# A change to a kernel

A Trainium2 kernel in raw Bass. Each change is traced through the code before it is run; then its result is given, and at the end why.

## The inputs

From the reference program:

~~~python
D_MODEL = 1024
BATCH = 1
SEQ = 256
DEPTH = 1
HEAD_DIM = 64
RWKV_HEADS = 6
RWKV_W = RWKV_HEADS * HEAD_DIM
D_DECAY_LORA = 64
D_AAA_LORA = 64
D_GATE_LORA = 128
RWKV_SPLITS = (RWKV_W, RWKV_W, RWKV_W, D_DECAY_LORA, D_AAA_LORA, D_GATE_LORA)
RWKV_COLS = sum(RWKV_SPLITS)
GN_EPS = 64e-5
NSA_Q_HEADS = 6
NSA_KV_GROUPS = 2
NSA_Q_PER_KV = NSA_Q_HEADS // NSA_KV_GROUPS
NSA_W = NSA_Q_HEADS * HEAD_DIM
NSA_KV_W = NSA_KV_GROUPS * HEAD_DIM
NSA_N_BRANCH = 3
NSA_SPLITS = (NSA_W,) + (NSA_KV_W,) * 6 + (NSA_Q_HEADS * NSA_N_BRANCH,)
NSA_COLS = sum(NSA_SPLITS)
CMP_LEN = 32
CMP_STRIDE = 16
CMP_HIDDEN = 128
SEL_LEN = 64
SEL_TOPK = 16
WINDOW = 512
Q_BLOCK = 64
FORCED_BONUS = 1e3
NEG_INF = -1e30
S5_GROUPS = 16
S5_CH = 16
S5_W = S5_GROUPS * S5_CH
S5_STATE = 64
DT_MIN = 0.001
DT_MAX = 0.1
D_MIX = RWKV_W + NSA_W + S5_W
N_IN = RWKV_COLS + NSA_COLS + S5_W
D_FF = 2816
CONV_W = 3
PLE_DIM = 256
NORM_EPS = 1e-6
DEPTH_2 = 2
N_POOL_LAYERS = DEPTH_2 // 2
ATTN_BLOCK = 128
def setup_inputs(seed=0):
    out = dict(first_inputs(seed))
    for name, value in second_inputs(seed + 1).items():
        if name != "x":
            out[name + "_2"] = value
    return out
def setup_inputs(seed=0):
    import zlib
    import numpy as np
    out = dict(_drawn_inputs(seed))
    spreads = {}
    factors = {'post_mix_norm': 3.738,
     'pre_ffn_norm': 3.498,
     'post_ffn_norm': 4.765,
     'rw_k_k': 7.73,
     'rw_k_a': 4.228,
     'rw_gn_w': 4.828,
     'rw_gn_b': 4.522,
     'cmp_pe_k': 64.0,
     'cmp_pe_v': 8.0,
     's5_lam_re': 64.0,
     's5_lam_im': 25.6,
     's5_log_dt': 26.544,
     's5_b_re': 36.896,
     's5_b_im': 35.752,
     's5_c_re': 36.808,
     's5_c_im': 36.28,
     'conv_b': 3.578,
     'ple_norm': 8.0,
     'ada_b_2': 3.27,
     'norm1_g_2': 7.089,
     'norm2_g_2': 4.892,
     'pool_scale_2': 3.654,
     'kv_norm_g_2': 8.0,
     'kv_ada_b_2': 8.0,
     'ffn_conv_b_2': 8.0}
    for name, (base, spread) in spreads.items():
        noise = np.random.default_rng([zlib.crc32(name.encode()), seed]).standard_normal(out[name].shape)
        drawn = base * np.exp(spread * noise) if base else spread * noise
        out[name] = __import__('jax').numpy.asarray(drawn.astype(out[name].dtype))
    for name, factor in factors.items():
        out[name] = (out[name] * factor).astype(out[name].dtype)
    return out
~~~

## The kernel

This version passes the check below. Parts that the changes do not touch are left out, as marked.

~~~python
import itertools
import math
from contextlib import ExitStack
import concourse.bass as bass
from concourse import mybir
F32 = mybir.dt.float32
F32R = mybir.dt.float32r
ALU = mybir.AluOpType
ACT = mybir.ActivationFunctionType
AX = mybir.AxisListType
P = 128
T = 256
D = 1024
KT = D // P
FF = 2816
FT = FF // P
HD = 64
BANKS = 8
SLOTS = 6
SLOT = 2048
# ... lines 21 to 50 left out
    def settle(self):
        for signal, value in self.open.values():
            self.eng.wait_ge(signal, value)
        self.open = {}
def two_block_kernel(nc, a, out):
    ctx = ExitStack()
    with ctx:
        sems = {}
        def sem(name):
            if name not in sems:
                sems[name] = ctx.enter_context(nc.semaphore(name))
            return sems[name]
# ... lines 63 to 102 left out
        HN, ARENA0, ARENA = SLOTS * SLOT, SLOTS * SLOT + 2 * KT * T, 27520
        def place(name, off, dtype, *dims):
            with ExitStack() as brief:
                if off:
                    brief.enter_context(nc.sbuf_tensor(name + "_offset", [P, off], F32))
                flat = brief.enter_context(nc.sbuf_tensor(name, [P, math.prod(dims)], dtype))
            return shaped(flat, *dims)
        ring = place("ring", 0, F32, SLOTS, SLOT)
        ring_lo = place("ring_lo", 0, F32R, SLOTS, SLOT)
# ... lines 112 to 117 stand in the diff
            n = math.prod(dims)
            assert off + n <= ARENA, (off, dims)
            flat = arena[:, off:off + n]
            return flat if len(dims) == 1 else shaped(flat, *dims)
        def parts(name, off, *dims):
            assert off + math.prod(dims) <= ARENA
            return place(name, ARENA0 + off, F32R, *dims)
# ... lines 125 to 169 left out
        TM = [[at(M0 + 768 * i, 2, 3, P) for i in range(6)] + [at(M0 + 15360 + 768 * i, 2, 3, P) for i in range(3)],
              [at(o, 2, 3, P) for o in (2816, 3584, 4352, 5664, 6432, M0 + 17664, M0 + 18432)] +
              [place("hn_a", HN, F32, 2, 3, P), place("hn_b", HN + KT * T, F32, 2, 3, P)]]
# ... lines 173 to 175 left out
        AM = [at(M0 + 10752, 3, 2, P), place("am_1", HN + KT * T, F32, 3, 2, P)]
        AU = [at(M0 + 11520, 3, 2, P), at(1536, 3, 2, P)]
        EB, HB = at(M0, 4, 3, P), at(M0 + 1536, 4, 3, P)
        ST = at(2816, 7, 3, P)
        Pend = at(5632, 3, 8)
        assert M0 + 17664 <= ARENA
        HI0 = ARENA - HI_SLOTS * SLOT
# ... lines 183 to 188 stand in the diff
        assert 13312 + FT * T <= HI0
        ct = at(5632, 2, 2, T)
        eT = at(8192, KT, T)
        eb, sqb, yb = at(6656, KT, T), at(8704, KT, T), at(10752, KT, T)
        pu = at(10240, KT, T)
# ... lines 194 to 201 left out
        hn2_lo, hn2_hi = parts("hn2_lo", 14400, KT, T), parts("hn2_hi", 16448, KT, T)
# ... lines 203 to 252 left out
        def mc(layer, which, i):
            j = 48 * layer + 8 * which + i
            return mod[:, j:j + 1]
        def kmaj(w, c0, c1, k0=0, k1=KT):
            return w.rearrange("(k p) n -> p k n", p=P)[:, k0:k1, c0:c1]
# ... lines 258 to 292 left out
        for f in range(3):
            for i in range(11):
                for x, nm in enumerate(("ug", "uu")):
                    chunk_src[nm, f, i] = k256(ffn_up[f], 11 * x + i)
                    split.add((nm, f, i))
            for m in range(4):
                for i in range(3):
                    chunk_src["down", f, m, i] = k256(ffn_down[f], m, 8 * i, min(8 * i + 8, FT))
# ... lines 301 to 333 left out
        def given_back(job):
# ... lines 335 to 344 left out
            if job[0] == "ug" and job[1] == 0:
                return sem("act_split"), job[2] + 1
            if job[0] == "uu" and job[1] > 0:
                return sem("act_split"), FT * job[1] + job[2] + 1
            if job[0] == "pg":
                return sem("h_ready"), 2 * KT + job[1] + 1
            if job[0] == "pp":
                return sem("x_split"), KT * 5 + job[1] + 1
# ... lines 353 to 358 stand in the diff
        for name, src in vecs:
            r, n, k = row0[name], src.shape[0], 0
            while k < n:
                m = min(n - k, P - (r + k) % P)
                pieces.append((r + k, m, src[k:k + m, :]))
# ... lines 364 to 372 left out
        conv_base = [0, 2 * FT, 3 * FT]
# ... lines 374 to 384 left out
        def _(pe):
# ... lines 386 to 408 left out
            def opened(job):
                bank = next_bank()
                numbered(job, bank)
                return banks[:, bank, :]
# ... lines 413 to 427 left out
            def chunk(key):
                if key not in begun:
                    in_turn(key)
                    begun.add(key)
                    if key == early[0]:
                        pe.wait_ge(sem("early_hi"), 1)
                    elif key in early:
                        pe.wait_ge(sem("early_lo"), early.index(key))
                    elif key in split:
                        pe.wait_ge(sem("lo_ready"), split_no[key] + 1)
                    else:
                        pe.wait_ge(*chunk_landed[key])
                used_at[key] = job_no[current[0]]
                chunk_used[key] = (psum_ready, used_at[key] + 1)
                if key in split or key in early:
                    k, n = KT if key in early else chunk_src[key][0].shape[1], 0
                    n = chunk_flat(key)[0].shape[1] // k
                    return [shaped(part, k, n) for part in chunk_flat(key)[1:]]
                return chunk_view(key)
            def copied(job):
                pe.wait_ge(*freed(job))
            def mm(o, l, r, start=True, stop=True, **k):
                return nc.tensor.matmul(o, l, r, start=start, stop=stop, **k)
            def close(ins, jobs=1):
                ins.then_inc(psum_ready, jobs)
# ... lines 453 to 459 left out
            def tile(job, key, c0, rhs, part=0, kts=KT, m=P, first=None, n=T):
                b = opened(job)
                w = chunk(key)[part]
                for k in range(kts):
                    if first:
                        first(k)
                    l = w[:, k, c0:c0 + m]
                    last = mm(b[0:m, 0:n], l, rhs[:, k, :], start=(k == 0), stop=(k == kts - 1))
                close(last)
            def three_passes(o, w, x, start, stop):
                (w_lo, w_hi), (x_lo, x_hi) = w, x
# ... lines 471 to 476 stand in the diff
                for k in range(KT):
                    last = three_passes(b[0:m, 0:T], [v[:, k, c0:c0 + m] for v in w], [v[:, k, :] for v in x],
                                        k == 0, k == KT - 1)
                close(last)
            def split_rows(job, outs, key, x):
                b = opened(job)
                w = chunk(key)
                for cols_, cut in outs:
                    for k in range(KT):
                        last = three_passes(b[:, cols_], [v[:, k, cut] for v in x], [v[:, k, :] for v in w],
# ... lines 487 to 491 left out
            def first_tiles(rnd, jobs, x, ks=tuple(range(KT)), ms=None, norm=None, idle=0):
                low, high = x
# ... lines 494 to 496 left out
                for job, key, c0 in jobs:
                    b = opened(job)[:, 0:T]
                    todo.append((b, [v[:, :, c0:c0 + P] for v in chunk(key)]))
                steadied(todo[0][0], idle)
                for n, k in enumerate(ks):
                    pe.wait_ge(sem("x_high"), KT * (rnd + 1) + n + 1)
                    for b, (w_lo, w_hi) in todo:
                        mm(b, w_hi[:, k, :], high[:, k, :], start=(n == 0), stop=False)
                        mm(b, w_lo[:, k, :], high[:, k, :], start=False, stop=False)
                for t, (b, (_, w_hi)) in enumerate(todo):
                    for n, k in enumerate(ks):
# ... lines 508 to 513 left out
                        last = mm(b, w_hi[:, k, :], low[:, k, :], start=False, stop=(n == KT - 1))
                    close(last, 2 if ms is not None and t == len(todo) - 1 else 1)
            def mean_square_of(i, b, sq, ks):
                for k in ks:
# ... lines 518 to 525 left out
                    for s in range(2):
                        last = mm(b[:, s:s + 1], sq[:, k, s * P:s * P + P], ones_mean[:, 0:1],
                                  start=(k == s == 0), stop=(k == KT - 1 or i == 2), skip_group_check=True)
# ... lines 529 to 542 left out
            def projection(rnd, name, key, x, ms=None, ks=tuple(range(KT)), idle=0):
                tiles = [((name, m), (key, m // 2), 128 * (m % 2)) for m in range(8)]
                first_tiles(rnd, tiles[:4], x, ks, ms[0] if ms else None, idle=idle)
                for t in tiles[4:7]:
                    split_tile(*t, x)
                if ms is None:
                    split_tile(*tiles[7], x)
                    return
                last_tile(tiles[7][0], tiles[7][1], x, ms)
            def last_tile(job, key, x, ms):
# ... lines 553 to 556 left out
                w = chunk(key)
                for k in range(KT):
                    last = three_passes(b[:, 0:T], [v[:, k, 128:256] for v in w], [v[:, k, :] for v in x],
# ... lines 560 to 569 left out
            def ada(n=1):
                for _ in range(n):
                    if ada_left:
# ... lines 573 to 582 left out
                        for k in range(KT):
                            key = ("ada", i, k // 4)
                            w = chunk(key)[0]
# ... lines 586 to 588 left out
                            last = mm(banks[q:q + 32, ADA_BANK, :], x, w[:, k % 4, :],
                                      start=(first and k < 4), stop=(final and k >= 4), tile_position=(0, q),
                                      skip_group_check=True)
# ... lines 592 to 614 left out
            xz = (hn_lo, hn_hi)
            zt = [(("rw", i) if i < 11 else ("q", i - 11), ("in", i // 2), 128 * (i % 2)) for i in range(14)]
            todo = []
            for job, key, c0 in zt[:2]:
                b = opened(job)[:, 0:T]
                todo.append((b, [v[:, :, c0:c0 + P] for v in chunk(key)]))
            for k in range(KT):
                pe.wait_ge(sem("x_high"), k + 1)
                for b, (_, w_hi) in todo:
                    mm(b, w_hi[:, k, :], hn_hi[:, k, :], start=(k == 0), stop=False)
            for k in range(KT):
                pe.wait_ge(sem("x_split"), k + 1)
                for b, (_, w_hi) in todo:
                    mm(b, w_hi[:, k, :], hn_lo[:, k, :], start=False, stop=False)
            pe.wait_ge(sem("first_lo"), 1)
            for b, (w_lo, _) in todo:
                for k in range(KT):
                    last = mm(b, w_lo[:, k, :], hn_hi[:, k, :], start=False, stop=(k == KT - 1))
# ... lines 633 to 703 left out
            def compressed_scores():
# ... lines 705 to 707 left out
                for s in range(2):
                    halves = [opened(("cs", s, x)) for x in range(2)]
# ... lines 710 to 818 left out
            def gram(name, s):
                lw, rw = {"N": (7, 6), "L": (6, 7), "MT": (8, 6), "Rb": (7, 9), "Rk": (8, 9)}[name]
                cut = slice(s * P, s * P + P)
                halves = [(opened((name, s, p)), slice(64 * p, 64 * p + 64)) for p in range(2)]
# ... lines 823 to 900 left out
            def outputs(s):
# ... lines 902 to 904 left out
                for c in range(3):
                    for p in range(2):
                        last = mm(b[64 * p:64 * p + 64, c * P:c * P + P], AU[s][:, c, 1, p * HD:p * HD + HD],
                                  KEEP[s][1][:, p, c, :], start=(c == 0), stop=False, skip_group_check=True)
                for c in range(3):
                    for p in range(2):
                        last = mm(b[64 * p:64 * p + 64, c * P:c * P + P], tok4[s][:, 3, c, p * HD:p * HD + HD],
                                  KEEP[s][2][:, p, c, :], start=False, stop=False, skip_group_check=True)
                copied(("st", 3 if s == 0 else 6))
                copied(("rt", s))
                for q in range(max(1, 4 * s), 4 * s + 4):
                    for c in range(3):
                        o = c * P + 32 * (q % 4)
                        last = mm(b[:, o:o + 32], ST[:, q - 1, c, :], W[9][:, c, 32 * q:32 * q + 32],
                                  start=False, stop=(q == 4 * s + 3), skip_group_check=True)
# ... lines 920 to 1001 left out
            projection(0, "out", "out", (hn_lo, hn_hi), (1, sqb), (3, 4, 5, 6, 7, 0, 1, 2))
# ... lines 1003 to 1010 left out
            def ffn(f, first, ms):
                tiles = [((nm, f, 2 * i + x), (nm, f, i), 128 * x) for i in range(FT // 2) for nm in ("ug", "uu")
                         for x in range(2)]
                begin = 4 if f else 3
                first_tiles(first, tiles[:begin], (hn_lo, hn_hi), norm=None if f else (2, sqb), idle=8 if f else 0)
                if f == 0:
                    for bank in kept:
                        held.remove(bank)
                    turn_of[0] = kept[0]
# ... lines 1020 to 1026 stand in the diff
                        pe.wait_ge(sem("eb_sum"), 1)
                        for s in range(2):
                            last = mm(b[:, s:s + 1], hn[:, 0, s * P:s * P + P], ones_mean[:, 0:1], start=(s == 0),
                                      skip_group_check=True)
                        close(last)
# ... lines 1032 to 1035 left out
                    outs = [opened(("down", f, 2 * m + i)) for i in range(2)]
# ... lines 1037 to 1040 left out
                    for c in range(3):
                        key = ("down", f, m, c)
                        w = chunk(key)
                        n = chunk_src[key][0].shape[1]
                        for i in range(2):
                            for k in range(n):
# ... lines 1047 to 1054 stand in the diff
                            current_job = current[0]
                            for x in range(2):
                                for s in range(2):
                                    last_banks[s, x] = opened(("fin", s, x))
                            current[0] = current_job
# ... lines 1060 to 1081 left out
            projection(2, "pg", "pleg", (hn_lo, hn_hi), (5, sqb), idle=13)
            def grouped(gq):
                for i in range(2):
                    copied(("pi", 2 * gq + i))
                for s in range(2):
                    b = opened(("pv", gq, s))
                    w = chunk(("pgrp", 0))[0]
# ... lines 1089 to 1092 left out
            def pooled(gq):
                for m in (2 * gq, 2 * gq + 1):
# ... lines 1095 to 1100 left out
                    mm(b[:, 0:BAND0], pv[:, 0, m * P:m * P + P], bands[:, gq, 0:BAND0], stop=False, skip_group_check=True)
                    close(mm(b[:, P:T], pv[:, 1, m * P:m * P + P], bands[:, gq, BAND0:BAND0 + P], start=False,
                             skip_group_check=True))
            tiles = [(("pi", m), ("pin", m // 2), 128 * (m % 2)) for m in range(8)]
            first_tiles(3, tiles[:4], (hn_lo, hn_hi), idle=9)
            split_tile(*tiles[4], (hn_lo, hn_hi))
            pe.wait_ge(sem("bands_ready"), 1)
            grouped(0)
            split_tile(*tiles[5], (hn_lo, hn_hi))
            grouped(1)
            pooled(0)
            split_tile(*tiles[6], (hn_lo, hn_hi))
            pooled(1)
            grouped(2)
            split_tile(*tiles[7], (hn_lo, hn_hi))
# ... lines 1116 to 1120 left out
            def keys(c, br, i):
                key, off = (("kv", 4 * br), 128 * i) if c == 0 else (("kv", 4 * br + c, i), 0)
                split_tile(("dk", c, br, i), key, off, (hn_lo, hn_hi))
            def queries(c, br, i):
                key, off = (("dq", 4 * br), 128 * i) if c == 0 else (("dq", 4 * br + c, i), 0)
                split_tile(("dq", c, br, i), key, off, (hn2_lo, hn2_hi))
            def values(c, br, s):
                b = opened(("dv", c, br, s))
                w = chunk(("kv", 12 + 4 * br + c))
                for k in range(KT):
                    last = three_passes(b[:, 0:T], [v[:, k, s * P:s * P + P] for v in (hn_lo, hn_hi)],
# ... lines 1132 to 1170 left out
            def dil_values(i):
# ... lines 1172 to 1181 left out
                for kt in range(s + 1):
                    for br in range(3):
                        for x in range(2):
                            col_ = HD * (2 * (hp % 2) + x)
                            last = mm(b[64 * x:64 * x + 64, 0:P], dv[:, c % 2, kt, br, col_:col_ + HD],
                                      dpt[s][x][:, 3 * kt + br, :], start=(kt == br == 0), stop=(kt == s and br == 2),
                                      skip_group_check=True)
                pe.wait_ge(sem("dil_rec"), i + 1)
                for x in range(2):
                    last = mm(b[64 * x:64 * x + 64, P:2 * P], dst[:, i % 4, 2, x:x + 1].broadcast_to([P, HD]), ident[:, :],
                              skip_group_check=True)
                close(last)
            first_tiles(6, [(("dk", 0, br, i), ("kv", 4 * br), 128 * i) for br in range(2) for i in range(2)],
                        (hn_lo, hn_hi), idle=8)
# ... lines 1196 to 1206 left out
            def out_passes(m, bank, ks):
                w = chunk(("do", m // 2))
                cut = slice(128 * (m % 2), 128 * (m % 2) + 128)
                for k in ks:
                    last = three_passes(banks[:, bank, 0:T], [v[:, k, cut] for v in w], (hn_lo[:, k, :], hn_hi[:, k, :]),
# ... lines 1212 to 1250 left out
            def take(job):
                eng.wait_ge(psum_ready, job_no[job] + 1)
                return bank_of(job)
# ... lines 1254 to 1303 left out
        def _(pool):
# ... lines 1305 to 1336 left out
            raw, low, high = chunk_flat(early[0])
            pool.wait_ge(sem("early_hi"), 1)
            led.emit(g.tensor_tensor(low, raw, high.bitcast(F32), ALU.subtract), sem("first_lo"))
# ... lines 1340 to 1421 left out
            def low_parts(keys):
                for key in keys:
                    raw, low, high = chunk_flat(key)
                    pool.wait_ge(sem("hi_ready"), split_no[key] + 1)
                    led.emit(g.tensor_tensor(low, raw, high.bitcast(F32), ALU.subtract), sem("lo_ready"))
# ... lines 1427 to 1441 left out
            for n, (l, sc, gn) in enumerate(((0, 1, cols("norm1", 8)), (0, 4, cols("norm2", 8)), (2, 1, cols("kv_norm", 8)),
                                             (1, 1, cols("norm1", 8, 8)))):
                c0 = 48 * l + 8 * sc
# ... lines 1445 to 1457 left out
        def _(dve):
# ... lines 1459 to 1479 left out
            def take(job):
                modulation_before(job)
                return take0(job)
# ... lines 1483 to 1485 left out
            def tt(o, x, y, op, signal=None, value=None):
                led.emit(v.tensor_tensor(o, x, y, op), signal, value)
# ... lines 1488 to 1490 left out
            def stt(o, x, s, y, op0, op1, signal=None, value=None):
                led.emit(v.scalar_tensor_tensor(out=o, in0=x, scalar=s, in1=y, op0=op0, op1=op1), signal, value)
# ... lines 1493 to 1497 left out
            def low_part(n, low, x, high):
                dve.wait_ge(sem("x_high"), KT + n + 1)
                tt(low, x, high.bitcast(F32), SUB, sem("x_split"))
# ... lines 1501 to 1523 left out
            def scaled_parts(i, gain, rnd, high, low, signal, shift=None, slots=None):
                wide, x = slots or norm_scale(i)
                n = len(x)
                for step in range(KT + n - 1):
# ... lines 1528 to 1532 left out
                    if step >= n - 1:
# ... lines 1534 to 1536 left out
                        if shift is None:
                            tt(low[:, k, :], y, high[:, k, :].bitcast(F32), SUB, sem("x_split"))
# ... lines 1539 to 1547 left out
            def early_low(c):
                raw, low, high = chunk_flat(early[c])
                dve.wait_ge(sem("early_hi"), c + 1)
                tt(low, raw, high.bitcast(F32), SUB, sem("early_lo"))
# ... lines 1552 to 1557 left out
            scaled_parts(0, lambda k: first_gain[:, k:k + 1], -1, hn_hi, hn_lo, sem("x_scaled"),
# ... lines 1559 to 1762 left out
            for i in range(3, 12):
# ... lines 1764 to 1804 left out
                elif i == 9:
# ... lines 1806 to 1812 left out
                    for c in range(3):
                        stt(W[5][:, c, :], rr[:, c, :], col("r_k", c), kk_[:, c, :], MUL, MUL,
                            sem("bonus_in") if c == 2 else None)
                    tt(W[7], W[4], W[3], MUL)
                    stt(W[6].rearrange("p a b -> p (a b)"), W[4].rearrange("p a b -> p (a b)"), -1.0,
# ... lines 1818 to 1865 left out
            for k in range(3, 8):
                low_part(k - 3, hn_lo[:, k, :], hn[:, k, :], hn_hi[:, k, :])
# ... lines 1868 to 1873 left out
            def block(q):
                s, r = q // 4, q % 4
                b = three(take(("H", s, r)))
                for c in range(3):
                    o = ST[:, 0, c, :] if q == 0 else HB[:, r, c, :]
                    stt(o, b[:, c, :], Pend[:, c, q:q + 1], head_ones[:, :], MUL, MUL,
# ... lines 1880 to 1890 left out
            def state(q):
                b = three(take(("st", q)))
                for c in range(3):
                    stt(ST[:, q, c, :], b[:, c, :], Pend[:, c, q:q + 1], HB[:, q % 4, c, :], MUL, ADD,
# ... lines 1895 to 1921 left out
            for c in range(3):
                stt(gw[c], zs[:, c, :], col("gn_w", c), gw[c], MUL, MUL)
            settle()
            for c in range(3):
                stt(gw[c], gw[c], col("gn_b", c), W[11][:, c, :], ADD, ADD)
# ... lines 1927 to 1929 left out
            for c in range(3):
                low_part(5 + c, hn_lo[:, c, :], gw[c], hn_hi[:, c, :])
            def add_normed_split(i, gain, y, rnd, high, low, next_gain=None):
                wide, x = norm_scale(i)
                scaled = []
                for k in range(KT + 2):
                    if k < KT:
                        if k >= 3:
                            dve.wait_ge(sem("x_split"), KT * (rnd + 1) + k - 2)
                        stt(x[k % 3], y[:, k, :], col(gain, k), wide, MUL, MUL)
# ... lines 1940 to 1943 left out
                    if k >= 2:
                        dve.wait_ge(sem("h_copied"), KT * (rnd - 1) + k - 1)
                        if next_gain is None:
                            tt(low[:, k - 2, :], x[(k - 2) % 3], high[:, k - 2, :].bitcast(F32), SUB, sem("x_split"))
                        else:
                            stt(low[:, k - 2, :], x[(k - 2) % 3], col(next_gain, k - 2), high[:, k - 2, :].bitcast(F32),
                                MUL, SUB, sem("x_split"))
            def ffn(f):
                W0, B0, n = (row0["conv_w"], row0["conv_b"], 44) if f == 0 else \
# ... lines 1953 to 1960 stand in the diff
                    else:
                        placed(("uu", f, j))
                    other, y = ct[:, u, 1 if f == 0 else 0, :], in_psum(j)
                    tt(act_hi[:, j, :], other, y, MUL)
                    tt(y, other, y, MUL, sem("act_ready"))
                def act_low(j):
                    dve.wait_ge(sem("act_ready"), FT * f + j + 1)
                    tt(act_lo[:, j, :], in_psum(j), act_hi[:, j, :].bitcast(F32), SUB, sem("act_split"))
# ... lines 1969 to 1974 stand in the diff
                            act_low(between)
                    dve.wait_ge(sem("conv_own"), conv_base[f] + (4 * (j // 2) + 2 * x + j % 2 if f == 0 else j) + 1)
                    t = ct[:, j % 2, x, :]
                    w = W0 + 22 * x + j
                    stt(t[:, 1:T], b[:, 0:T - 1], par[:, w + n:w + n + 1], t[:, 1:T], MUL, ADD)
# ... lines 1980 to 1983 left out
                    stt(t[:, 2:T], b[:, 0:T - 2], par[:, w:w + 1], t[:, 2:T], MUL, ADD,
# ... lines 1985 to 1987 left out
                for j in range(0, FT, 2):
# ... lines 1989 to 1997 left out
                    product(j + 1)
                    if f == j == 0:
                        modulation_before(("uu", 0, 2))
                act_low(FT - 1)
# ... lines 2002 to 2007 stand in the diff
            def modulated(i, n, rnd, low, high, shift, **k):
                return scaled_parts(i, lambda k: gsc[:, 8 * n + k:8 * n + k + 1], rnd, high, low, sem("x_scaled"), shift, **k)
            for k in range(1, 6):
                add_square(1, k, sqb)
            add_normed_split(1, "post_mix", yb, 1, hn_hi, hn_lo, "pre_ffn")
# ... lines 2013 to 2032 left out
            for k in range(KT):
                stt(eb[:, k, :], eb[:, k, :], col("ple_norm", k), wide, MUL, MUL, sem("eb_scaled"))
            for k in range(1, 6):
                add_square(3, k, sqb)
            add_normed_split(3, "post_ffn", yb, 2, hn_hi, hn_lo)
            dve.wait_ge(sem("h_copied"), 2 * KT)
            settle()
            gated = []
            for m in range(KT + 1):
                if m < KT:
                    dve.wait_ge(sem("pg_act"), m + 1)
                    g = bank_of(("pg", m))[:, 0:T]
                    stt(g, g, 1.0, eb[:, m, :], ADD, MUL)
                    gated.append((g, led.count["dve_own"]))
                if m:
                    g, n = gated[m - 1]
                    own_done(n)
                    stt(h[:, m - 1, :], g, 0.5, h[:, m - 1, :], MUL, ADD, sem("h_ready"))
# ... lines 2051 to 2053 left out
            modulated(5, 0, 3, hn_lo, hn_hi, 0)
# ... lines 2055 to 2070 left out
            for m in range(8):
                b = take(("po", m))
                stt(h[:, m, :], b[:, 0:T], mc(0, 2, m), h[:, m, :], MUL, ADD, *freed(("po", m)))
# ... lines 2074 to 2076 left out
            modulated(6, 1, 5, hn_lo, hn_hi, 24)
            ffn(1)
            settle()
            wide, _ = modulated(7, 2, 6, hn_lo, hn_hi, 96)
# ... lines 2081 to 2083 left out
            def dil_bias(i):
# ... lines 2085 to 2088 left out
                for job, brs in (("da", (0, 1)), ("db", (2,))) if s else (("da", (0, 1, 2)),):
                    for x in range(2):
                        b = take((job, i, x))
                        for n, br in enumerate(brs):
                            stt(dsc[s][:, x, br * nk:br * nk + nk], bdist[:, br, s, 0:nk],
# ... lines 2094 to 2129 left out
            for m in (6, 7):
                low_part(64 + m, hn_lo[:, m, :], attn[:, m, :], hn_hi[:, m, :])
            for m in range(8):
                b = take(("dw", m))
                stt(h[:, m, :], b[:, 0:T], mc(1, 2, m), h[:, m, :], MUL, ADD, *freed(("dw", m)))
# ... lines 2135 to 2137 left out
            modulated(8, 4, 9, hn_lo, hn_hi, 72)
# ... lines 2139 to 2148 left out
        def _(act_):
# ... lines 2150 to 2153 left out
            def af(o, x, func=ACT.Identity, signal=None, value=None, **k):
                led.emit(nc.scalar.activation(o, x, func, **k), signal, value)
            def sums_before(job):
                while sum_jobs and job_no[sum_jobs[0]] < job_no[job]:
                    aj = sum_jobs.pop(0)
                    af(late_sums if aj[1] else sums, take0(aj), ACT.Identity, *freed(aj))
# ... lines 2160 to 2162 left out
            def reach(job, limit=99):
                sums_before(job)
                while high_done[0] < len(split_order) and limit:
# ... lines 2166 to 2181 left out
                    raw, _, high = chunk_flat(key)
                    af(high, raw, ACT.Identity, sem("hi_ready"))
                    high_done[0] += 1
            def take(job):
                reach(job)
                return take0(job)
# ... lines 2188 to 2190 left out
            def high_part(x_hi, x, **k):
                af(x_hi, x, ACT.Identity, sem("x_high"), **k)
# ... lines 2193 to 2221 left out
            def early_high(c):
# ... lines 2223 to 2225 left out
                raw, _, high = chunk_flat(early[c])
                af(high, raw, ACT.Identity, sem("early_hi"))
# ... lines 2228 to 2240 left out
            def rw(i):
                b = take(("rw", i))
                af(zs[:, i, :], b[:, 0:T], ACT.Identity, sem("shift_own"), scale=omm(i))
# ... lines 2244 to 2246 left out
            def vtok_(s):
                b = take(("vtok", s))
                af(vtok[:, s, :], b[:, 0:T], ACT.Identity, *freed(("vtok", s)))
            def kc_(i):
                b = take(("kc", i))
                for g in range(2):
                    group = b[64 * g:64 * g + 64, :]
                    af(kcs[0:64, 2 * i + g, :], group[:, 0:T])
                    af(kcs[64:128, 2 * i + g, 0:T - 1], group[:, 1:T], ACT.Identity,
                       *(freed(("kc", i)) if g else (None, None)))
            def kd_(i):
                b = take(("kd", i))
                for g in range(2):
                    for x in range(2):
                        af(kd[64 * x:64 * x + 64, 2 * i + g, :], b[64 * g:64 * g + 64, 0:T], ACT.Identity,
                           *(freed(("kd", i)) if g == x == 1 else (None, None)))
            def u_(i):
                b = take(("u", i))
                af(uT[:, i, :], b[:, 0:T], ACT.Identity, *freed(("u", i)))
# ... lines 2266 to 2282 left out
            for i in range(4):
                q = slice(32 * i, 32 * i + NCMP)
                af(chid[q, :], b[q, 0:P], ACT.Identity, *(freed(("cmq",)) if i == 3 else (None, None)))
# ... lines 2286 to 2290 left out
            af(kcT[:, :, :], shaped(b[:, 0:30], 2, NCMP), ACT.Identity, *freed(("kcT",)))
# ... lines 2292 to 2303 left out
            def nsa_copy(i):
# ... lines 2305 to 2308 left out
                af(npt[:, u].rearrange("p (a b) c -> p a b c", a=2)[:, :, 0:s + 1, :],
                   shaped(b, 2, 2, P)[:, :, 0:s + 1, :], ACT.Identity, *freed(("np", i)))
            nsa_exp(0)
            for i in range(12):
# ... lines 2313 to 2329 left out
                elif i == 7:
# ... lines 2331 to 2333 left out
                    for c in range(3):
                        b = take(("gp", c))
                        af(W[10][:, c, :], b[:, 0:T], ACT.Identity, *freed(("gp", c)))
# ... lines 2337 to 2345 left out
            for c in range(3):
                b = take(("oT", c))
                high_part(hn_hi[:, 3 + c, :], b[:, 0:T])
                af(hn[:, 3 + c, :], b[:, 0:T], ACT.Identity, *freed(("oT", c)))
# ... lines 2350 to 2352 left out
            for s in range(2):
                for p in range(2):
                    act_.wait_ge(sem("tri_first"), 2 * s + p + 1)
                    b = take(("L", s, p))
                    af(TM[s][3][:, p], shaped(b[:, 0:384], 3, P), ACT.Identity, *freed(("L", s, p)))
            def tokens_out(s, xs):
                for x in xs:
                    b = take(("tk", s, x))
                    o = AM[s][:, :, 0, :] if x == 0 else tok4[s][:, x]
                    af(o, shaped(b[:, 0:384], 3, P), ACT.Identity, *freed(("tk", s, x)))
            for name, _l, _r, add, dst_ in INV:
                if add is None:
                    for s in range(2):
                        b = take((name, s, 1))
                        af(tmat(s, dst_)[:, 1], shaped(b[:, 0:384], 3, P), ACT.Identity, *freed((name, s, 1)))
                if name in ("Y1", "Ya"):
                    tokens_out(0, (0, 1) if name == "Y1" else (2, 3))
            def solved(s):
                b = take(("au", s, 1))
                af(AU[s][:, :, :, HD:P], shaped(b[:, 0:384], 3, 2, HD), ACT.Identity, *freed(("au", s, 1)))
            def outputs(s):
                b = take(("ol", s))
                af(zs[:, 0:3, s * P:s * P + P], shaped(b[:, 0:384], 3, P), ACT.Identity, *freed(("ol", s)))
# ... lines 2376 to 2381 left out
            def ple(m):
                b = take0(("pl", m))
                af(eb[:, m, :], b[:, 0:T], ACT.Identity, *freed(("pl", m)))
            for c in range(3):
                af(zs[:, 3 + c, :], take0(("gm", c))[:, 0:T], ACT.Square, sem("gn_sq"))
            for c in range(3):
                af(zs[:, c, :], bank_of(("gm", c))[:, 0:T], ACT.Identity, *freed(("gm", c)))
# ... lines 2389 to 2397 left out
            def out_squares(i, jobs, y, k0=0):
                sqrt_table()
                for k, job in enumerate(jobs, k0):
# ... lines 2401 to 2403 left out
                    af(y[:, k, :], b[:, 0:T], ACT.Identity, *freed(job))
            def modulate(i, n, high, sh, slots=None):
                high_parts(i, n, high, lambda k: mod[:, sh + k:sh + k + 1], slots)
            def ffn(f):
                W0, B0, n = (row0["conv_w"], row0["conv_b"], 44) if f == 0 else \
                    (row0["fconv_w"] + 66 * (f - 1), row0["fconv_b"] + 22 * (f - 1), 22)
                def own(x, j):
                    if f == 0:
                        if j or x:
                            reach((("ug", "uu")[x], f, j))
                        act_.wait_ge(sem("normed"), 4 * (j // 2) + 2 * x + j % 2 + 1)
# ... lines 2415 to 2420 stand in the diff
                    af(ct[:, j % 2, x, :], b[:, 0:T], ACT.Identity, sem("conv_own"), scale=par[:, w:w + 1],
                       bias=par[:, bc:bc + 1])
                def gated(j):
                    if f or j:
                        reach(("uu", f, j))
                    t = ct[:, j % 2, 0, :]
                    if f == 0:
                        act_.wait_ge(sem("conv_done"), j + 1)
                        af(bank_of(("ug", f, j))[:, T:2 * T], t, ACT.Gelu_apprx_tanh, sem("gate_act"))
# ... lines 2430 to 2442 stand in the diff
            root(1)
            ple(2)
            x = norm_slots(1)
            for k in range(KT):
                if k == 0:
# ... lines 2448 to 2451 left out
                af(h[:, k, :], x[k % 3], ACT.Identity, sem("h_copied"))
# ... lines 2453 to 2456 left out
            af(wide_sb, take0(("wd", 2))[:, 0:T], ACT.Identity, *freed(("wd", 2)))
            ffn(0)
            act_.wait_ge(psum_ready, job_no["uu", 0, FT - 1] + 1)
# ... lines 2460 to 2466 left out
            for k in range(KT):
                act_.wait_ge(sem("h_ready"), 8 + k + 1)
                high_part(hn_hi[:, k, :], x[k % 3])
                af(h[:, k, :], x[k % 3], ACT.Identity, sem("h_copied"))
# ... lines 2471 to 2484 left out
            def pool_in(m):
                b = take(("pi", m))
                af(pu[:, m, :], b[:, 0:T], ACT.Identity, *freed(("pi", m)))
            def grouped(gq):
                b = take(("pv", gq, 0))
                af(pv[:, 0, gq * T:gq * T + T], b[:, 0:T], ACT.Identity, *freed(("pv", gq, 0)))
            def pooled(m):
                b = take(("pp", m))
                high_part(eT_hi[:, m, :], b[:, 0:T], scale=col("pool_scale", m))
                af(b[:, T:2 * T], b[:, 0:T], ACT.Identity, sem("pp_scaled"), scale=col("pool_scale", m))
# ... lines 2495 to 2520 left out
            def keys_out(c, br, i):
                b = take(("dk", c, br, i))
                af(dk[:, c % 2, 2 * br + i, :], b[:, 0:T], ACT.Identity, *freed(("dk", c, br, i)))
            def values_out(c, br, s):
                b = take(("dv", c, br, s))
                af(dv[:, c % 2, s, br, :], b[:, 0:T], ACT.Identity, *freed(("dv", c, br, s)))
            def queries_out(c, br, i):
                b = take0(("dq", c, br, i)) if (c, i) == (3, 1) else take(("dq", c, br, i))
                af(dq[:, c % 2, 2 * br + i, :], b[:, 0:T], ACT.Identity, *freed(("dq", c, br, i)), scale=0.125)
# ... lines 2530 to 2566 left out
            for i in range(16):
                if i >= 2:
                    act_.wait_ge(psum_ready, job_no["dy", i - 2] + 1)
                for x in range(2):
                    b = take(("dp", i, x, 0)) if 0 < i < 12 else take0(("dp", i, x, 0))
                    af(dpt[i % 2][x][:, 0:3, :], shaped(b[:, 0:384], 3, P), ACT.Identity, *freed(("dp", i, x, 0)))
# ... lines 2573 to 2589 left out
            for k in range(KT):
# ... lines 2591 to 2593 left out
                af(h_last[:, k, :], h[:, k, :], ACT.Identity, sem("h_gained"), scale=col("final", k))
            root(9)
            act_.wait_ge(sem("rs_small"), NORM_ORDER.index(9) + 1)
            for x in range(2):
                b = take0(("fin", 1, x))
                af(outt[:, 1, 512 * x:512 * x + 512], b, ACT.Identity, *freed(("fin", 1, x)), scale=rs_of(9)[:, 3:4])
# ... lines 2600 to 2621 left out
~~~

## The check

Each version is built for the chip and then run in the instruction-level simulator with its race detector on. The run must end, and the outputs must be finite and agree with the reference within bounds. A version can fail by a data race, a semaphore race, a deadlock, NaN or inf, wrong values, a read of memory that it has not written, or a refusal by the build. The simulator fills memory that was never written with NaN and refuses most reads of bytes that still belong to an earlier tile.

## Change 1, to the kernel above

~~~diff
--- before.py
+++ after.py
@@ -112,6 +112,7 @@
         hn = place("hn", HN, F32, KT, T)
         hn_lo = place("hn_lo", HN, F32R, KT, T)
         hn_hi = place("hn_hi", HN + KT * T, F32R, KT, T)
+        hn_pair = place("hn_pair", HN, F32R, 2, KT, T)
         h_last = place("h_last", HN + KT * T, F32, KT, T)
         arena = place("arena", ARENA0, F32, 1, ARENA)[:, 0, :]
         def at(off, *dims):
@@ -183,6 +184,7 @@
         ring_hi = parts("ring_hi", HI0, HI_SLOTS, SLOT)
         act = at(0, FT, T)
         act_lo, act_hi = parts("act_lo", 0, FT, T), parts("act_hi", 13312, FT, T)
+        act_pair = parts("act_pair", 0, 2, 13312)[:, :, 0:FT * T].rearrange("p a (t n) -> p a t n", n=T)
         early_pair = parts("early_hi", M0 + 6144, 2, SLOT)
         early_hi = [early_pair[:, 0, :], early_pair[:, 1, :], parts("early_third", M0 + 17664, 1, SLOT)[:, 0, :]]
         eT_lo, eT_hi = parts("eT_lo", 8192, KT, T), parts("eT_hi", 0, KT, T)
@@ -353,6 +355,8 @@
             if job[0] == "gw":
                 return sem("x_split"), KT + 6 + job[1]
             return None
+        def half_no(x, f, j):
+            return 2 * (FT - 2) * (f - 1) + 4 * (j // 2 - 1) + 2 * x + j % 2 + 1
         def freed(job):
             return given_back(job) or (bank_free[bank_no[job]], free_rank[job])
         pieces = []
@@ -471,6 +475,17 @@
                 mm(o, w_hi, x_hi, start=start, stop=False)
                 mm(o, w_hi, x_lo, start=False, stop=False)
                 return mm(o, w_lo, x_hi, start=False, stop=stop)
+            def two_passes(b, w, pair, high, start, stop):
+                w_lo, w_hi = w
+                mm(b, w_hi, pair, start=start, stop=False, skip_group_check=True)
+                return mm(b[:, T:2 * T], w_lo, high, start=False, stop=stop, skip_group_check=True)
+            def paired_tile(job, key, c0):
+                b = opened(job)
+                w = chunk(key)
+                for k in range(KT):
+                    last = two_passes(b, [v[:, k, c0:c0 + P] for v in w], hn_pair[:, :, k, :], hn_hi[:, k, :],
+                                      k == 0, k == KT - 1)
+                close(last)
             def split_tile(job, key, c0, x, m=P):
                 b = opened(job)
                 w = chunk(key)
@@ -1020,7 +1035,10 @@
                     spread(2, False)
                     ada_columns()
                 for t in tiles[begin:]:
-                    split_tile(*t, (hn_lo, hn_hi))
+                    if f:
+                        paired_tile(*t)
+                    else:
+                        split_tile(*t, (hn_lo, hn_hi))
                 for m in range(4):
                     if f == 0 and m == 2:
                         b = opened(("ms", 4))
@@ -1047,8 +1065,13 @@
                                 t = 8 * c + k
                                 if m == 0 and i == 0:
                                     pe.wait_ge(sem("act_split"), FT * f + t + 1)
-                                last = three_passes(outs[i][:, 0:T], [v[:, k, i * P:i * P + P] for v in w],
-                                                    (act_lo[:, t, :], act_hi[:, t, :]), t == 0, t == FT - 1)
+                                halves = [v[:, k, i * P:i * P + P] for v in w]
+                                if f and 2 * m + i < 7:
+                                    last = two_passes(outs[i], halves, act_pair[:, :, t, :], act_hi[:, t, :],
+                                                      t == 0, t == FT - 1)
+                                else:
+                                    last = three_passes(outs[i][:, 0:T], halves, (act_lo[:, t, :], act_hi[:, t, :]),
+                                                        t == 0, t == FT - 1)
                             if c == 2:
                                 close(last, 2 if m == i == 0 else 1)
                         if f == 2 and (m, c) == (3, 1):
@@ -1953,8 +1976,15 @@
                     (row0["fconv_w"] + 66 * (f - 1), row0["fconv_b"] + 22 * (f - 1), 22)
                 def in_psum(j):
                     return bank_of(("ug", f, j))[:, T:2 * T] if f == 0 else bank_of(("uu", f, j))[:, 0:T]
+                def joined(x, j):
+                    b = take((("ug", "uu")[x], f, j))
+                    dve.wait_ge(sem("half_copied"), half_no(x, f, j))
+                    tt(b[:, 0:T], b[:, T:2 * T], ct[:, j % 2, 1, :], ADD, sem("half_joined"))
                 def product(j):
                     u = j % 2
+                    if f and j > 1:
+                        joined(1, j)
+                        settle()
                     dve.wait_ge(sem("gate_act"), FT * f + j + 1)
                     if f:
                         take(("uu", f, j))
@@ -1969,6 +1999,8 @@
                 def convolved(x, j, between=None):
                     nm = ("ug", "uu")[x]
                     b = take((nm, f, j))
+                    if f and j > 1:
+                        joined(x, j)
                     if f == 0:
                         tt(b[:, 0:T], b[:, 0:T], wide_sb, MUL, sem("normed"))
                         if between is not None:
@@ -2002,6 +2034,9 @@
                 if f:
                     for m in range(8):
                         b = take(("down", f, m))
+                        if m < 7:
+                            stt(h[:, m, :], b[:, T:2 * T], mc(f - 1, 5, m), h[:, m, :], MUL, ADD)
+                            settle()
                         stt(h[:, m, :], b[:, 0:T], mc(f - 1, 5, m), h[:, m, :], MUL, ADD, *freed(("down", f, m)))
                         if 2 <= m <= 6:
                             add_square(7 if f == 1 else 9, m - 1, hn)
@@ -2415,6 +2450,8 @@
                         b = bank_of((("ug", "uu")[x], f, j))
                     else:
                         b = take(("ug", f, j))
+                        if j > 1:
+                            act_.wait_ge(sem("half_joined"), half_no(x, f, j))
                     if j >= 2:
                         act_.wait_ge(sem("act_ready" if x or f else "gate_act"), FT * f + j - 1)
                     w, bc = W0 + 2 * n + 22 * x + j, B0 + 22 * x + j
@@ -2430,13 +2467,29 @@
                     else:
                         act_.wait_ge(*freed(("ug", f, j)))
                         af(t, t, ACT.Silu, sem("gate_act"))
+                def half_copy(x, j):
+                    b = take((("ug", "uu")[x], f, j))
+                    if x == 0 and j > 3:
+                        act_.wait_ge(sem("half_joined"), half_no(1, f, j - 2))
+                    af(ct[:, j % 2, 1, :], b[:, 0:T], ACT.Identity, sem("half_copied"))
                 for j in range(0, FT, 2):
+                    paired = f and j
+                    if paired:
+                        half_copy(0, j)
                     own(0, j)
+                    if paired:
+                        half_copy(0, j + 1)
+                        gated(j)
                     own(0, j + 1)
-                    gated(j)
+                    if paired:
+                        half_copy(1, j)
+                    else:
+                        gated(j)
                     if f == 0:
                         own(1, j)
                     gated(j + 1)
+                    if paired:
+                        half_copy(1, j + 1)
                     if f == 0:
                         own(1, j + 1)
             out_squares(1, [("out", m) for m in range(8)], yb)
~~~

### Trace

1. Hunks.
- `hn_pair`: F32R [2, KT, T] at HN, over `hn_lo` and `hn_hi`.
- `act_pair`: F32R, rows at arena 0 and 13312, cut to FT*T columns.
- `half_no`: count for `half_copied` and `half_joined`.
- `two_passes`, `paired_tile`: one 512-column matmul, one onto columns T:2T.
- `ffn` on PE: for f>0, `tiles[begin:]` are paired.
- Down projection: paired for f>0 and tiles 0..6.
- DVE `joined`, called in `product` and `convolved`; touches `ct[:, j%2, 1]` and the ug/uu banks.
- DVE extra `stt` on `b[:, T:2T]` for m<7.
- ACT `own` waits on `half_joined`; new `half_copy`; loop reordered.

2. Layout. HN=12288, KT*T=2048, so `hn_pair[:,0]` is `hn_lo` and `hn_pair[:,1]` is `hn_hi`; it ends at 16384 = ARENA0. `act_pair` spans 26624 ≤ 27520; row 0 is `act_lo` (0), row 1 `act_hi` (13312), 5632 columns each. The `_offset` filler plus tensor is 16384+26624 words, below the arena's 16384+27520. The moving operands are [128,2,256] with steps 2048 and 13312 elements, under the 32768 at which the Trainium skill, SBUF — State Buffer, says the 16-bit step fails. The output is 512 fp32, one bank. Both are F32R like `w_hi`.

3. Who writes these bytes? DVE writes them as `hn_lo`, `act_lo`, `act_hi`, ACT as `hn_hi`; no instruction writes under `hn_pair` or `act_pair`. Both are fresh `nc.sbuf_tensor` allocations made by `place`, read as matmul operands. Does the printed kernel read across names elsewhere? `h_last` is written by `af(h_last[:, k, :], ...)` under its own name. `chunk_flat` returns raw, low and high: `low` is written by the `tensor_tensor`, `high` by `af(high, raw, ...)`, and read back as `high.bitcast(F32)`, a view of the same tensor. `hn` is written by `af(hn[:, 3 + c, :], ...)` before `low_part` reads it, and then `hn_lo` is rewritten in place under its own name. `hn_a`, `am_1`, `early_pair` each have their own writers or are sliced from one tensor. Every printed alias is written under the name that reads it. Separate F32 and F32R placements over one range, with the explicit bitcasts, fit a simulator that tracks ownership by tensor. The check states that most reads of bytes still belonging to an earlier tile are refused. `hn_pair[:, :, 0, :]` in the first `paired_tile` of f=1 reads bytes last written as `hn_lo` and `hn_hi`: a read through a tensor that was never written.

4. Accumulation. k=0: `mm(b, w_hi, pair, start=True)` clears the bank's bits and writes all 512 columns: 0:T gets w_hi·x_lo, T:2T gets w_hi·x_hi. The second matmul adds w_lo·x_hi onto T:2T, bits set. By the Trainium skill, PSUM — Partial Sum Buffer, of these matmuls only the one with `first_mm` clears bits, so k=1..7 add. The halves sum to the three passes.

5. Which tiles are paired? f>0: begin=4; `tiles[:4]` are ug0, ug1, uu0, uu1, unpaired. j≥2 is paired, matching `f and j > 1` on DVE and `paired = f and j` (j even) on ACT.

6. `half_no`. f=1: (0,2)→1, (0,3)→2, (1,2)→3, (1,3)→4, (0,4)→5; last (1,21)→36+2+1+1=40. f=2 begins at 41. ACT copy order per pair: (0,j), (0,j+1), (1,j), (1,j+1), equal to the numbering. DVE order is partly left out (1989–1997); `product(j+1)` is last, and `convolved(0,·)` must precede the gate. With convolved j, convolved j+1, product j, product j+1, the joins count in the same order.

7. Deadlock? j=2, f=1: ACT half_copy(0,2) → DVE joined → ACT own(0,2) waits `half_joined`≥1 and `act_ready`≥23 (product 0) → half_copy(0,3) → gated(2) waits `freed(ug,2)` from DVE's convolution of 2, which needs only `conv_own`. DVE convolved(0,3) waits `half_copied`≥2, already issued. own(0,3) waits joined 2 and `act_ready`≥24, which is product(1), earlier on DVE. half_copy(1,2) feeds product(2), whose `gate_act`≥25 came from gated(2). If the hidden lines put product(j) before convolved(0,j+1), ACT's own(0,j+1) would block before half_copy(1,j); those lines are left out, and no cycle appears in the printed ones.

8. Reuse of `ct[:, u, 1]`. half_copy(1,2) overwrites slot 0, last read by join 1; own(0,2) waited ≥1. half_copy(1,3): own(0,3) waited ≥2. half_copy(0,4) waits `half_no(1,1,2)`=3; (0,5) waits 4. For j=2,3 with f=2, the last joins that read these slots are 39 and 40 of f=1, far upstream through the down projection and norms. For f=1, f=0's products read slot 1, likewise upstream. Closed.

9. Read-after-write. `joined` signals `half_joined`; in `product` a `settle()` follows. Whether `emit` with a signal records the op in `open` is left out. In `convolved`, DVE's `stt` reading `b[:, 0:T-1]` comes after the wait on `conv_own`, which ACT raises after waiting `half_joined`: ordered through ACT.

10. PSUM conflicts. ACT's half_copy read ends before `half_copied`, which DVE waits on; DVE's write ends before ACT's own read. own's read finishes before DVE's `stt` via `conv_own`. On uu banks ACT only copies. `joined` has one PSUM input and one SBUF input, and the new `stt` has `b` in PSUM and `h` in SBUF, so the one-PSUM-input rule holds.

11. Down. Tiles 0..6 are paired; tile 7 stays three-pass, matching `if m < 7`. The wait `act_split ≥ FT*f+t+1` covers `act_lo`, itself computed after `act_ready`, so `act_hi` too. h += gate·(T:2T), `settle()`, then h += gate·(0:T), freeing the bank on the second. `close(last, 2 if m == i == 0 else 1)` points to a second job attached to tile 0; its lines (1032–1035) are left out, so whether it uses that bank's upper half cannot be read. `act_pair` repeats the ownership question of step 3, met later.

12. Weighing. Arithmetic, counts and orderings close on printed lines; the mixed shapes (output [128,512], moving [128,2,256]) have equal element counts. The open item is step 3: `hn_pair` and `act_pair` are new tensors that nothing writes, laid over bytes owned by `hn_lo`/`hn_hi` and `act_lo`/`act_hi`. That read occurs on every schedule, first at tile (ug,1,2), ahead of any possible race in steps 9 and 11. The forecast is a refused read of bytes holding another tile's data; a pass follows only if ownership goes by address alone.

Verdict before the run: it reads memory that it has not written, or goes out of bounds (chance of passing: 38 in 100).

### Result

The version read memory that it had not written, or went out of bounds.

~~~text
RuntimeError: Attempt to read data for sbuf tensor hn_pair (id: 43) accessed memory that's potentially conflicting with
  - hn_lo (line 108, 
~~~

## Trying a fix

Step 3 found this fault: `hn_pair` (id: 43) is the unwritten name being read, and `hn_lo`, allocated at line 108, is the writer's; the message is cut there. Both pairs must own their halves' writes, so the low and high names have to become their slices.

~~~diff
--- before.py
+++ after.py
@@ -111,7 +111,6 @@
         ring_lo = place("ring_lo", 0, F32R, SLOTS, SLOT)
         hn = place("hn", HN, F32, KT, T)
-        hn_lo = place("hn_lo", HN, F32R, KT, T)
-        hn_hi = place("hn_hi", HN + KT * T, F32R, KT, T)
         hn_pair = place("hn_pair", HN, F32R, 2, KT, T)
+        hn_lo, hn_hi = hn_pair[:, 0, :, :], hn_pair[:, 1, :, :]
         h_last = place("h_last", HN + KT * T, F32, KT, T)
         arena = place("arena", ARENA0, F32, 1, ARENA)[:, 0, :]
@@ -184,6 +183,6 @@
         ring_hi = parts("ring_hi", HI0, HI_SLOTS, SLOT)
         act = at(0, FT, T)
-        act_lo, act_hi = parts("act_lo", 0, FT, T), parts("act_hi", 13312, FT, T)
         act_pair = parts("act_pair", 0, 2, 13312)[:, :, 0:FT * T].rearrange("p a (t n) -> p a t n", n=T)
+        act_lo, act_hi = act_pair[:, 0, :, :], act_pair[:, 1, :, :]
         early_pair = parts("early_hi", M0 + 6144, 2, SLOT)
         early_hi = [early_pair[:, 0, :], early_pair[:, 1, :], parts("early_third", M0 + 17664, 1, SLOT)[:, 0, :]]
~~~

Writes through `hn_lo`, `hn_hi`, `act_lo` and `act_hi` now belong to the tensors that the paired matmuls read, at unchanged addresses, as with `early_pair`. Space does not grow. The gap between the `act_pair` rows holds other data, which is harmless if the simulator tracks exact bytes. The run stopped at the first paired tile, so a race or deadlock around `joined` or the doubled `stt` may still show. A pass is more likely than not. Chance of passing: 77 in 100.

The patched version passed the check.

The run confirms that slicing both pairs passes the check. The `act_pair` half was not tested alone, and the patched version was not run on a chip. Addresses, accesses and waits stay the same, so the patch only quiets the check; it gives up no overlap and no part of the change.

## Why change 1 failed

The check supplies the deciding rule: most reads through one tensor of bytes that belong to another are refused, even at the right addresses. Before the change, `split_tile` and `three_passes` took the low and high parts separately, each under its writer's name. On a chip no harm follows from this: the Trainium skill, SBUF — State Buffer, describes an operand as a start address with steps and counts, and these are unchanged.

The trace in hindsight. Step 3 decided it, and its reading of who writes these bytes holds. The message settles step 12's doubt: ownership goes by tensor, not by address alone. The second overlap, `act_pair` (step 11), is not named in the printed message; the patched version removes it too. Step 3's "Every printed alias is written under the name that reads it" rested partly on left-out lines (`chunk_flat`, the writers of `hn_a`). Steps 6, 7, 9 and 11 also rested on left-out lines; the patched version keeps that code, and the check found no deadlock, race or wrong value there. So step 12's "Arithmetic, counts and orderings close on printed lines" said too much for the counts and orderings.

To carry over. When a change lays one SBUF tensor over the bytes of another, check through which tensor those bytes were last written before each read; the simulator refuses most reads through one tensor of bytes that belong to another, while slices of one tensor share its ownership.
